# A change to a kernel

A Trainium2 kernel in raw Bass. Each change is traced through the code before it is run; then its result is given, and at the end why.

## The inputs

From the reference program:

~~~python
D_MODEL = 2048
BATCH = 1
SEQ = 256
DEPTH = 1
DEC_BATCH = 8
DEC_SEQ = 1
PAST_LEN = 2048
PAGE_SIZE = 128
F32 = jnp.float32
HEAD_DIM = 128
RET_HEADS = D_MODEL // (2 * HEAD_DIM)
NSA_HEADS = D_MODEL // (2 * HEAD_DIM)
NSA_KV_HEADS = 2
RET_W = RET_HEADS * HEAD_DIM
NSA_W = NSA_HEADS * HEAD_DIM
KV_W = NSA_KV_HEADS * HEAD_DIM
MIX_W = RET_W + NSA_W
RET_CHUNK = 128
RET_ROPE_THETA = 10000.0
ROPE_THETA = 500000.0
ROT_DIM = HEAD_DIM // 4
CMP_BLOCK = 64
SEL_TOPK = 16
WINDOW = 512
WIN_Q_BLOCK = 128
SEL_Q_BLOCK = 64
N_GROUPS = 4
EXPERTS_PER_GROUP = 8
N_EXPERTS = N_GROUPS * EXPERTS_PER_GROUP
EXPERT_TOPK = 2
D_EXPERT = 512
MOE_BLOCK = 128
LN_EPS = 1e-5
GN_EPS = 1e-5
NEG = -1e30
DEEPNORM_ALPHA = (2 * DEPTH) ** 0.25
DEEPNORM_BETA = (8 * DEPTH) ** -0.25
SPLITS = (RET_W, RET_W, RET_W, RET_W, NSA_W, KV_W, KV_W, KV_W, KV_W, KV_W, KV_W, NSA_HEADS * 3)
IN_W = sum(SPLITS)
kernel_name = 'retnet_nsa_hymba_hmoe_deepnorm_step'
~~~

The reference program's inputs, by name, type and shape:

~~~text
x_prompt: float32 [1, 256, 2048]
x_sample: float32 [8, 1, 2048]
cache_cmp_k: float32 [1, 160, 128, 2, 128]
cache_cmp_v: float32 [1, 160, 128, 2, 128]
cache_sel_k: float32 [1, 160, 128, 2, 128]
cache_sel_v: float32 [1, 160, 128, 2, 128]
cache_win_k: float32 [1, 8, 512, 2, 128]
cache_win_v: float32 [1, 8, 512, 2, 128]
state_ret: float32 [1, 8, 8, 128, 128]
page_table: int32 [8, 16]
w_in: float32 [1, 2048, 6680]
w_cmp_k: float32 [1, 64, 128]
w_cmp_v: float32 [1, 64, 128]
ret_gn_g: float32 [1, 1024]
w_o: float32 [1, 2048, 2048]
ln1_g: float32 [1, 2048]
ln1_b: float32 [1, 2048]
w_group: float32 [1, 2048, 4]
b_group: float32 [1, 4]
w_expert: float32 [1, 2048, 32]
b_expert: float32 [1, 32]
w_gate: float32 [1, 32, 2048, 512]
w_up: float32 [1, 32, 2048, 512]
w_down: float32 [1, 32, 512, 2048]
ln2_g: float32 [1, 2048]
ln2_b: float32 [1, 2048]
~~~

## The kernel

This version passes the check below. Parts that the changes do not touch are left out, as marked.

~~~python
from contextlib import ExitStack
import numpy as np
import concourse.bass as bass
from concourse import mybir
F32 = mybir.dt.float32
I32 = mybir.dt.int32
ALU = mybir.AluOpType
F32R = mybir.dt.float32r
ACT = mybir.ActivationFunctionType
AX_X = mybir.AxisListType.X
P = 128
D = 2048
KT = D // P
NP_TOK, NS_TOK = 256, 8
T = NP_TOK + NS_TOK
TOK = ((0, 128), (128, 128), (256, 8))
DH = 128
H = 8
KV = 2
# ... lines 20 to 24 left out
CHUNK = 512
PAST, PAGE, CB = 2048, 128, 64
NPAGE = PAST // PAGE
NBLK = PAST // CB
WIN = 512
TOPK = 16
NG, EPG, NE, DE = 4, 8, 32, 512
BS = 64
MAXB = NE + (2 * T - NE) // BS + 1
SCALE = DH ** -0.5
# ... lines 35 to 43 left out
    at, places = 0, {}
# ... lines 45 to 60 left out
    two = lambda a: np.concatenate([a[:P], a[P:]], 1)
# ... lines 62 to 101 left out
class Counter:
    def __init__(self, eng, sem):
        self.eng, self.sem, self.base, self.k, self.i, self.per = eng, sem, 0, 0, None, 0
    def enter(self, i, per):
        self.base, self.k, self.i, self.per = self.base + self.k, 0, i, per
# ... lines 107 to 111 left out
    def link(self, ins):
        ins.then_inc(self.sem, 1)
        self.k += 1
        self.eng.wait_ge(self.sem, self.value())
class Memory:
    pass
def view(base, first, *dims):
    v = base[:, first:first + int(np.prod(dims))]
    if len(dims) == 1:
        return v
    names = "abcd"[:len(dims)]
    return v.rearrange(f"p ({' '.join(names)}) -> p {' '.join(names)}", **dict(zip(names, dims)))
class Taker:
    def __init__(self, base, first, end):
        self.base, self.at, self.end = base, first, end
    def __call__(self, *dims):
        v = view(self.base, self.at, *dims)
        self.at += int(np.prod(dims))
        assert self.at <= self.end, (self.at, self.end)
        return v
# ... lines 132 to 141 left out
RING, PROJ, XT0 = 0, 20480, 33840
WORK = XT0 + KT * T
# ... lines 144 to 146 left out
END = 52040
KEEP = 700
def phase_a(nc, a, o, m, sem):
    arena, ps, proj, xt, cst = m.arena, m.ps, m.proj, m.xt, m.cst
    ring = view(arena, RING, 8, 4, CHUNK)
    work = Taker(arena, WORK, KVC)
    gath = work(16, KV * DH)
    wsl = work(16, DH)
    sst = work(2, CHUNK)
    w_gl = m.small(KT, NGL)
# ... lines 157 to 162 stand in the diff
    gl_ready = sem("gl_ready")
    acc_free = sem("acc_free")
    s_out = [sem("s_out0"), sem("s_out1")]
    rows_in, rows_ready = sem("rows_in"), sem("rows_ready")
    gathered, gath_free = sem("gathered"), sem("gath_free")
    wsl_in, wsl_free = sem("wsl_in"), sem("wsl_free")
    w_in = a["w_in"].rearrange("(k p) n -> p k n", p=P)
    with nc.Block() as block:
        @block.sync
        def _(sp):
            sp.dma_start(xt, a["x_t"].rearrange("p (k t) -> p k t", k=KT)).then_inc(loaded, 16)
            with sp.Fori(0, 6) as i:
                for j in range(8):
                    sp.wait_ge(w_free, i * 8 + (j + 1))
                    cols = i * 1024 + (j // 4) * 512
                    sp.dma_start(ring[:, j], w_in[:, (j % 4) * 4:(j % 4) * 4 + 4, bass.ds(cols, CHUNK)]
                                 ).then_inc(w_full[j], 16)
            for j in range(4):
                sp.wait_ge(w_free, 48 + j + 1)
                sp.dma_start(ring[:, j], w_in[:, j * 4:j * 4 + 4, 12 * CHUNK:13 * CHUNK]).then_inc(w_full[j], 16)
        @block.tensor
        def _(pe):
            pe.sem_inc(w_free, 8)
            pe.wait_ge(loaded, 16)
            def chunk(u, banks_free, full):
                pe.wait_ge(acc_free, banks_free)
                for j in range(4 * u, 4 * u + 4):
                    pe.wait_ge(w_full[j], full)
# ... lines 191 to 208 left out
        def _(act):
            act.sem_inc(acc_free, 6)
            act.dma_start(cst[:, 0:a["const_p"].shape[1]], a["const_p"]).then_inc(consts_in, 16)
            act.dma_start(w_gl, a["w_gl"].rearrange("p (k n) -> p k n", k=KT)).then_inc(consts_in, 16)
            for t in (0, 1):
                act.dma_start(m.wrep[t * CB:(t + 1) * CB, 0, :], a["w_cmp_k"]).then_inc(consts_in, 16)
                act.dma_start(m.wrep[t * CB:(t + 1) * CB, 1, :], a["w_cmp_v"]).then_inc(consts_in, 16)
            def read_out(u, ready, col, n, sample_to):
# ... lines 217 to 220 left out
                for t in (0, 1):
                    nc.scalar.copy(proj[:, t, col], ps[:, 3 * u + t, 0:n]).then_inc(acc_free, 1)
                nc.scalar.copy(sst[0:NS_TOK, u, 0:n], ps[0:NS_TOK, 3 * u + 2, 0:n]).then_inc(acc_free, 1)
                act.wait_ge(acc_free, 6 + 3 * ready)
                act.dma_start(sample_to, sst[0:NS_TOK, u, 0:n]).then_inc(s_out[u], 16)
# ... lines 226 to 231 left out
            read_out(0, 13, slice(12 * CHUNK, 13 * CHUNK), CHUNK, m.ps_w)
            read_out(1, 14, slice(GL, IN_W), NGL, m.ps_g)
            for u in (0, 1):
                act.wait_ge(s_out[u], 112)
        @block.gpsimd
        def _(pool):
            for g in (0, 1):
# ... lines 239 to 244 stand in the diff
                for quarter in range(4):
                    pool.wait_ge(wsl_free, 4 * kind + quarter + 1)
                    pool.dma_start(wsl, a[("w_cmp_k", "w_cmp_v")[kind]][quarter * 16:quarter * 16 + 16, :]
                                   .unsqueeze(0).broadcast_to([P, 16, DH])).then_inc(wsl_in, 16)
                    for g in (0, 1):
                        n += 1
                        pool.wait_ge(gath_free, n)
                        pool.indirect_dma_start(
                            out=gath.rearrange("p a b -> p (a b)"), out_offset=None,
                            in_=a[("cmp_k", "cmp_v")[kind]],
                            in_offset=bass.IndirectOffsetOnAxis(ap=gather_row[:, 4 * g + quarter:4 * g + quarter + 1], axis=0),
                        ).then_inc(gathered, 16)
# ... lines 257 to 265 stand in the diff
            done.link(v.memset(m.pooled, 0.0))
            n = 0
            for kind in (0, 1):
                for quarter in range(4):
                    v.wait_ge(wsl_in, 16 * (4 * kind + quarter + 1))
                    for g in (0, 1):
                        n += 1
                        v.wait_ge(gathered, 16 * n)
                        x4 = gath.rearrange("p j (k d) -> p j k d", k=KV)
                        done.link(v.tensor_tensor(x4, x4, wsl.unsqueeze(2).broadcast_to([P, 16, KV, DH]), ALU.mult))
                        for w in (8, 4, 2, 1):
                            done.link(v.tensor_tensor(gath[:, 0:w], gath[:, 0:w], gath[:, w:2 * w], ALU.add))
# ... lines 278 to 283 stand in the diff
    c_ = lambda n, r=P: cst[0:r, CP[n][0]:CP[n][0] + CP[n][1]]
    kt = m.small(2, KV, NP_TOK)
    kc4 = m.small(KV, 4)
    vc4 = m.small(KV * DH)
    gates = m.small(2, NGL)
    mean, var = m.small(2, H), m.small(2, H)
    mx, nm, sm, rc = (m.small(2, 3) for _ in range(4))
    k_out = m.small(H, DH)
# ... lines 292 to 300 left out
    cw = view(arena, WORK + 5760, 2, 2, KV * DH)
    n_w = Taker(arena, WORK, WORK + 5760)
    q_stage, q_t = n_w(2, 2, P), n_w(2, P)
    prob = n_w(2, 516)
    prob_t, prob_c = n_w(2, 512), n_w(256)
    zero = n_w(KV * DH)
# ... lines 307 to 313 stand in the diff
        @block.sync
        def _(sp):
            for n, (out, col) in enumerate((("p_ck", CK), ("p_cv", CV), ("p_sk", SK), ("p_sv", SV))):
                if n == 0:
                    sp.wait_ge(S["b_roped"], 3)
                sp.dma_start(o[out].rearrange("a b (t p) k d -> p (a b t) (k d)", p=P), proj[:, :, col:col + KV * DH]
                             ).then_inc(S["b_stored"], 16)
            for out, col in (("p_wk", WK), ("p_wv", WV)):
                rows = o[out].rearrange("a b (t p) k d -> p (a b t) (k d)", p=P)
                sp.dma_start(rows[:, 2:4, :], proj[:, :, col:col + KV * DH]).then_inc(S["b_stored"], 16)
                sp.wait_ge(S["zero_ready"], 1)
                for t in (0, 1):
                    sp.dma_start(rows[:, t, :], zero).then_inc(S["b_stored"], 16)
# ... lines 327 to 332 stand in the diff
            A.activation(gates, proj[:, :, GL:IN_W], ACT.Sigmoid).then_inc(S["b_gates"], 1)
            act.wait_ge(S["b_roped"], 2)
            with act.Fori(0, H) as h:
                act.wait_ge(S["r_t"], h + 1)
                A.copy(stage[:, 0:2, :], proj[:, :, bass.ds(h * DH + RQ, DH)])
                A.copy(stage[:, 2:4, :], proj[:, :, bass.ds(h * DH + RK, DH)]).then_inc(S["r_staged"], 1)
            A.activation(proj[:, :, RG:RG + 1024], proj[:, :, RG:RG + 1024], ACT.Silu).then_inc(S["b_silu"], 1)
            act.dma_start(gn, a["gn_g"].broadcast_to([P, H * DH])).then_inc(S["gn_in"], 16)
            act.wait_ge(S["gn_var"], 1)
            A.activation(var, var, ACT.Sqrt, bias=c_("eps"), scale=1.0 / DH).then_inc(S["gn_std"], 1)
            for br in (0, 1):
                act.wait_ge(S["kt_t"], 1)
                A.copy(kt[:, br], ps[:, 5 + br, :].rearrange("p (k t) -> p k t", k=KV)).then_inc(S["kt_in"], 1)
            act.wait_ge(S["c4_ready"], 1)
            A.copy(kc4, ps[:, 7, 0:8].rearrange("p (k b) -> p k b", k=KV)).then_inc(S["c4_in"], 1)
            A.copy(vc4[0:4, :], ps[0:4, 7, 256:512]).then_inc(S["c4_in"], 1)
# ... lines 349 to 352 left out
            with act.Fori(0, G) as g:
                for kv in range(KV):
                    head = g * DH + (NQ + kv * G * DH)
                    A.copy(q_stage[:, kv], proj[:, :, bass.ds(head, DH)]).then_inc(S["n_staged"], 1)
                    act.wait_ge(S["n_max"], g * 2 + kv + 1)
# ... lines 358 to 362 left out
                    last.then_inc(S["n_exp"], 1)
                    act.wait_ge(S["n_pt"], g * 2 + kv + 1)
                    A.copy(prob_t[:, 0], ps[:, 4, :]).then_inc(S["n_ev"], 1)
                    act.wait_ge(S["n_o"], g * 2 + kv + 1)
                    A.copy(xt[:, bass.ds(g + (H + kv * G), 1), 0:256], ps[:, 7, 0:256].unsqueeze(1)
                           ).then_inc(S["n_out"], 1)
        @block.vector
        def _(v):
# ... lines 371 to 376 left out
            v.sem_inc(S["b_roped"], 1)
            rope(v, done, by_head(RK, H), cr, sr, scratch)
            done.link(v.tensor_scalar(proj[:, :, RK:RV], proj[:, :, RK:RV], RET_SCALE, None, ALU.mult))
            v.sem_inc(S["b_roped"], 1)
            for n, col in ((H, NQ), (KV, CK), (KV, SK), (KV, WK)):
                rope(v, done, by_head(col, n), cn, sn, [s[:, :, 0:n, 0:16] for s in scratch])
            v.sem_inc(S["b_roped"], 1)
# ... lines 384 to 389 left out
            with v.Fori(0, H) as h:
# ... lines 391 to 404 left out
                v.sem_inc(S["r_ev"], 1)
# ... lines 406 to 450 left out
                    v.tensor_scalar(nm, mx, -1.0, None, ALU.mult).then_inc(S["n_max"], 1)
# ... lines 452 to 460 left out
                    v.sem_inc(S["n_prob"], 1)
                    v.wait_ge(S["n_pt"], n)
                    v.tensor_copy(prob_c[0:4, :], ps[0:4, 6, 0:256])
                    v.tensor_copy(prob_t[:, 1], ps[:, 5, :]).then_inc(S["n_ev"], 1)
# ... lines 465 to 467 left out
        def _(pe):
            ident = c_("ident")
# ... lines 470 to 515 left out
            with pe.Fori(0, G) as g:
                for kv in range(KV):
# ... lines 518 to 527 left out
                    pe.wait_ge(S["n_prob"], n)
# ... lines 529 to 532 left out
                    last.then_inc(S["n_pt"], 1)
                    pe.wait_ge(S["n_ev"], n * 2)
# ... lines 535 to 538 left out
                    pe.matmul(ps[:, 7, 0:256], vc4[0:4, kv * DH:(kv + 1) * DH], prob_c[0:4, :],
                              start=False, stop=True).then_inc(S["n_o"], 1)
                    pe.wait_ge(S["n_out"], n)
def phase_s(nc, a, o, m, sem):
    arena, ps, xt, ident = m.arena, m.ps, m.xt, m.cst[:, 0:P]
    (_, CP), (cs, CS), _ = constants()
    w = Taker(arena, PROJ, XT0)
    ct = w(cs.shape[1])
    s_ = lambda n, r=64: ct[0:r, CS[n][0]:CS[n][0] + CS[n][1]]
    rq, rk, rg, nq, gnr, kv5, kvw = (w(DH) for _ in range(7))
    v_new = w(KV * DH)
    gate = w(3)
    rs = [w(64) for _ in range(4)]
# ... lines 552 to 558 stand in the diff
    imp8, score = w(256), w(NBLK + 1)
    selrow = w(NBLK + 1)
    mx, nm, sm, rc = (w(3) for _ in range(4))
    osum, otmp, ot_r = w(DH), w(DH), w(64)
    mean, var = w(1), w(1)
    prob = view(arena, WORK, PAST + 16 + WIN)
    probs, probw = prob[0:64, 0:PAST + 8], prob[0:64, PAST + 8:PAST + 16 + WIN]
    new_cols = prob[0:64, PAST:PAST + 16]
    pt = view(arena, WORK + 2600, 23, 64)
    pown = view(arena, WORK + 4100, 2, 20, 64)
# ... lines 569 to 630 stand in the diff
            pool.wait_ge(S["s_roped_out"], 32)
            for n, out in enumerate(("s_ck", "s_cv", "s_sk", "s_sv")):
# ... lines 633 to 639 stand in the diff
            rows = lambda n: m.ps_a[n].rearrange("s (h d) -> (s h) d", d=DH)
            act.dma_start(ct, a["const_s"]).then_inc(S["s_in"], 16)
            for dst, n in ((rq, 0), (rk, 1), (rg, 3), (nq, 4), (kv5, 5)):
                act.dma_start(dst[0:64, :], rows(n)).then_inc(S["s_in"], 16)
# ... lines 644 to 649 left out
            A.activation(gate[0:64, :], gate[0:64, :], ACT.Sigmoid).then_inc(S["s_gate"], 1)
            A.activation(rg[0:64, :], rg[0:64, :], ACT.Silu).then_inc(S["s_silu"], 1)
            act.wait_ge(S["s_tr"], 1)
            A.copy(tr.rearrange("p a b -> p (a b)")[:, 0:288], ps[:, 0, 0:288]).then_inc(S["s_tr_in"], 1)
            for b in range(NS_TOK):
                act.wait_ge(S["s_st_new"], b + 1)
                act.dma_start(o["s_ret"][0, b].rearrange("h d e -> d h e"), s_new[b % 2]).then_inc(S[f"s_st_out{b % 2}"], 16)
            act.wait_ge(S["s_st_o"], 8)
            A.copy(ot_r, ps[:, 1, 0:64]).then_inc(S["s_otr"], 1)
            act.wait_ge(S["s_or"], 1)
            A.copy(osum[0:64, :], ps[0:64, 2, 0:DH]).then_inc(S["s_or_in"], 1)
# ... lines 661 to 663 left out
            act.wait_ge(S["s_ft"], 1)
            A.copy(xt[:, 0:H, NP_TOK:T], ps[:, 3, 0:64].rearrange("p (s h) -> p h s", h=H)).then_inc(S["s_ftin"], 1)
            act.wait_ge(S["s_kct"], 1)
            A.copy(kct.rearrange("p a b -> p (a b)"), ps[:, 4, :]).then_inc(S["s_kct_in"], 1)
# ... lines 668 to 678 stand in the diff
            act.wait_ge(S["s_pt"], 1)
            A.copy(pt[:, 0:8, :].rearrange("p a b -> p (a b)"), ps[:, 0, :]).then_inc(S["s_pt_in"], 1)
            A.copy(pt[:, 8:16, :].rearrange("p a b -> p (a b)"), ps[:, 1, :]).then_inc(S["s_pt_in"], 1)
            A.copy(pt[:, 16:22, :].rearrange("p a b -> p (a b)"), ps[:, 2, 0:384]).then_inc(S["s_pt_in"], 1)
            A.copy(pt[0:16, 22, :], ps[0:16, 2, 384:448]).then_inc(S["s_pt_in"], 1)
            act.wait_ge(S["s_ot"], 1)
            A.copy(xt[:, H:2 * H, NP_TOK:T], ps[:, 3, 0:64].rearrange("p (s h) -> p h s", h=H)).then_inc(S["s_fin"], 1)
            act.wait_ge(S["s_fin"], 1)
        @block.vector
        def _(v):
# ... lines 689 to 699 left out
            v.sem_inc(S["s_rot"], 1)
            v.wait_ge(S["s_tr_in"], 1)
            gam = s_("gamma", P).unsqueeze(2).broadcast_to([P, H, DH])
            for b in range(NS_TOK):
                v.wait_ge(S[f"s_st_in{b % 2}"], 32 * (b // 2 + 1))
                if b >= 2:
                    v.wait_ge(S["s_st_o"], b - 1)
# ... lines 707 to 709 left out
                v.tensor_tensor(s_new[b % 2], s_old[b % 2], v_rep[b % 2], ALU.add).then_inc(S["s_st_new"], 1)
# ... lines 711 to 716 left out
            last.then_inc(S["s_q"], 1)
# ... lines 718 to 734 left out
            v.tensor_scalar(nm[0:64, 0:1], mx[0:64, 0:1], -1.0, None, ALU.mult).then_inc(S["s_cmax"], 1)
# ... lines 736 to 738 left out
            v.tensor_scalar(prob_c[0:64, :], prob_c[0:64, :], rc[0:64, 0:1], None, ALU.mult).then_inc(S["s_cprob"], 1)
            v.wait_ge(S["s_imp"], 1)
# ... lines 741 to 743 left out
            done.link(v.memset(score[0:16, NBLK - 1:NBLK + 1], -NEG))
            other = score[0:16, :].unsqueeze(1).broadcast_to([16, NBLK + 1, NBLK + 1])
            mine = score[0:16, :].unsqueeze(2).broadcast_to([16, NBLK + 1, NBLK + 1])
            v.tensor_tensor(cmpt[0:16], other, mine, ALU.is_gt)
            done.link(v.tensor_tensor(eqt[0:16], other, mine, ALU.is_equal))
            done.link(v.tensor_tensor(eqt[0:16], eqt[0:16], s_("earlier", 16).rearrange("p (a b) -> p a b", a=NBLK + 1), ALU.mult))
            done.link(v.tensor_tensor(cmpt[0:16], cmpt[0:16], eqt[0:16], ALU.add))
            done.link(v.tensor_reduce(selrow[0:16, :], cmpt[0:16], AX_X, ALU.add))
# ... lines 752 to 762 stand in the diff
            done.link(v.memset(probw[:, 8:9], NEG))
            v.tensor_reduce(mx[0:64, 1:2], probs, AX_X, ALU.max)
            done.link(v.tensor_reduce(mx[0:64, 2:3], probw, AX_X, ALU.max))
            v.tensor_scalar(nm[0:64, 1:3], mx[0:64, 1:3], -1.0, None, ALU.mult).then_inc(S["s_max"], 1)
            v.wait_ge(S["s_exp"], 1)
            v.wait_ge(S["s_gate"], 1)
# ... lines 769 to 773 left out
            v.sem_inc(S["s_prob"], 1)
            v.wait_ge(S["s_pt_in"], 4)
            for b in range(NS_TOK):
                if b >= 2:
                    v.wait_ge(S["s_vst"], b - 1)
                v.tensor_tensor(pown[:, b % 2], pt[:, 0:20, :], s_("own_row", P)[:, 64 * b:64 * b + 64].unsqueeze(1).broadcast_to([P, 20, 64]),
                                ALU.mult).then_inc(S["s_pown"], 1)
            v.wait_ge(S["s_vst"], 8)
            half = s_("half")
            done.link(v.tensor_scalar(r64(osum), ps[0:64, 7, 0:DH], half[:, 0:1], None, ALU.mult))
            v.scalar_tensor_tensor(r64(osum), ps[0:64, 7, DH:2 * DH], half[:, 1:2], r64(osum), ALU.mult, ALU.add
                                   ).then_inc(S["s_half"], 1)
        @block.tensor
        def _(pe):
# ... lines 788 to 791 left out
            pe.transpose(ps[:, 0, 256:288], kvw[0:32, :], ident[0:32, 0:32]).then_inc(S["s_tr"], 1)
            pe.wait_ge(S["s_tr_in"], 1)
            for b in range(NS_TOK):
# ... lines 795 to 798 left out
                last.then_inc(S["s_st_o"], 1)
            pe.wait_ge(S["s_otr"], 1)
            pe.transpose(ps[0:64, 2, 0:DH], ot_r, ident).then_inc(S["s_or"], 1)
# ... lines 802 to 808 left out
            pe.wait_ge(S["s_q"], 1)
            for dst, keys in ((slice(0, 256), [kct[:, kv, :] for kv in range(KV)]),
                              (slice(256, 264), [tr[:, 3, :].rearrange("p (s x) -> p x s", x=8)[:, 4 + kv, :] for kv in range(KV)]),
                              (slice(264, 272), [tr[:, 4, 0:32].rearrange("p (s x) -> p x s", x=4)[:, kv, :] for kv in range(KV)])):
                for kv in range(KV):
                    last = pe.matmul(ps[0:64, 5, dst], q_kv[:, kv, :], keys[kv], start=(kv == 0), stop=(kv == 1))
            last.then_inc(S["s_c"], 1)
            pe.wait_ge(S["s_cprob"], 1)
            pe.matmul(ps[0:16, 6, 0:256], s_("to_kv")[0:64, :], prob_c[0:64, :], start=True, stop=True).then_inc(S["s_imp"], 1)
# ... lines 818 to 835 stand in the diff
                    src = probs[:, n * P:(n + 1) * P]
                elif n < 20:
                    src = probw[:, 8 + (n - 16) * P:8 + (n - 15) * P]
                elif n < 22:
                    src = prob_c[0:64, (n - 20) * P:(n - 19) * P]
                else:
                    src = new_cols
                rows = 16 if n == 22 else P
                last = pe.transpose(ps[0:rows, n // 8, (n % 8) * 64:(n % 8) * 64 + 64], src, id64)
            last.then_inc(S["s_pt"], 1)
            pe.wait_ge(S["s_pt_in"], 4)
            for g in (0, 1):
                pe.matmul(ps[0:64, 7, 0:256], pt[:, 20 + g, :], m.pooled[:, 1, g, :], start=(g == 0), stop=False)
            pe.matmul(ps[0:64, 7, 0:256], pt[0:16, 22, :], v_new[0:16, :], start=False, stop=False)
# ... lines 850 to 857 stand in the diff
                last.then_inc(S["s_vst"], 1)
            pe.wait_ge(S["s_half"], 1)
            pe.transpose(ps[:, 3, 0:64], osum[0:64, :], id64).then_inc(S["s_ot"], 1)
def phase_c(nc, a, o, m, sem):
    arena, ps, xt = m.arena, m.ps, m.xt
    _, _, (cr, CR) = constants()
    ring = view(arena, RING, 8, 4, CHUNK)
# ... lines 865 to 876 left out
    el, sel, c8 = sm(3, NG, EPG), sm(3, EPG), sm(3, EPG)
# ... lines 878 to 889 left out
    S = {n: sem(n) for n in names.split()}
    w_full = [sem(f"c_wfull{j}") for j in range(8)]
    w_o = a["w_o"].rearrange("(k p) n -> p k n", p=P)
    with nc.Block() as block:
        @block.sync
        def _(sp):
            for i in range(2):
                for j in range(8):
                    if i:
                        sp.wait_ge(S["c_free"], j + 1)
                    cols = i * 1024 + (j // 4) * 512
                    sp.dma_start(ring[:, j], w_o[:, (j % 4) * 4:(j % 4) * 4 + 4, cols:cols + CHUNK]).then_inc(w_full[j], 16)
            sp.wait_ge(S["c_h"], 3)
            for t, (t0, n) in enumerate(TOK):
                sp.dma_start(m.h_d[t0:t0 + n, :], h[0:n, t, :]).then_inc(S["c_hst"], 16)
            sp.wait_ge(S["c_hst"], 48)
        @block.gpsimd
        def _(pool):
            pool.dma_start(tok_id, a["tok_id"]).then_inc(S["c_tmp"], 16)
            pool.memset(zero_i, 0).then_inc(S["c_zero"], 1)
            pool.wait_ge(S["c_zero"], 1)
            pool.dma_start(m.slot_d.rearrange("(s b) o -> s (b o)", s=BS), zero_i[0:BS, :]).then_inc(S["c_zst"], 16)
            pool.wait_ge(S["c_zst"], 16)
            pool.wait_ge(S["c_tmp"], 16)
            pool.wait_ge(S["c_pos"], 1)
            for k in (0, 1):
                for t, (_, n) in enumerate(TOK):
                    pool.indirect_dma_start(out=m.slot_d, out_offset=bass.IndirectOffsetOnAxis(ap=m.pos[0:n, k, t:t + 1], axis=0),
                                            in_=tok_id[0:n, t:t + 1], in_offset=None).then_inc(S["c_scat"], 16)
            pool.wait_ge(S["c_scat"], 96)
            pool.dma_start(m.slot_tok[0:BS, :], m.slot_d.rearrange("(b s) o -> s (b o)", s=BS),
                           allow_slow_non_contiguous=True).then_inc(S["c_slot"], 16)
            pool.wait_ge(S["c_slot"], 16)
# ... lines 923 to 1038 left out
        def _(pe):
# ... lines 1040 to 1052 left out
            ident = r_("ident")
# ... lines 1054 to 1074 left out
def phase_d(nc, a, o, m, sem):
    ps = m.ps
    ident = m.cr[:, 0:P]
    stack = ExitStack()
    def own(name, *dims, dt=F32):
        return stack.enter_context(nc.sbuf_tensor(name, [P, *dims], dt))
# ... lines 1081 to 1091 left out
    S = {n: sem(n) for n in names.split()}
    full = [sem(f"d_full{j}") for j in range(ring)]
# ... lines 1094 to 1096 left out
    with nc.Block() as block:
# ... lines 1098 to 1100 left out
        def _(sp):
            n_blocks = filled(sp)
            with sp.Fori(0, MAXB) as b:
                with sp.If(b < n_blocks):
                    e = sp.value_load(m.btab[0:1, bass.ds(b, 1)], min_val=0, max_val=NE - 1)
                    for j in range(12):
                        sp.wait_ge(S["d_split"], b * 12 + (j + 1))
                        to = raw[:, j % ring]
                        if j < 8:
                            src = (wg, wu)[j % 2][e, :, 4 * (j // 2):4 * (j // 2) + 4, :]
                            sp.dma_start(to.rearrange("p (k f) -> p k f", k=4), src).then_inc(full[j % ring], 16)
                        else:
                            sp.dma_start(to, wd[e, :, j - 8, :]).then_inc(full[j % ring], 16)
        @block.gpsimd
        def _(pool):
            n_blocks = filled(pool)
            def fetch():
                pool.indirect_dma_start(out=xg[0:BS, :], out_offset=None, in_=m.h_d,
                                        in_offset=bass.IndirectOffsetOnAxis(ap=m.cur_tok[0:BS, :], axis=0)).then_inc(S["d_xg"], 16)
            pool.tensor_copy(m.cur_tok[0:BS, :], m.slot_tok[0:BS, 0:1]).then_inc(S["d_xgfree"], 1)
            pool.wait_ge(S["d_xgfree"], 1)
            fetch()
            with pool.Fori(0, MAXB - 1) as b:
                with pool.If(b < n_blocks):
                    pool.wait_ge(S["d_xt"], b + 1)
                    pool.tensor_copy(m.cur_tok[0:BS, :], m.slot_tok[0:BS, bass.ds(b + 1, 1)]).then_inc(S["d_xgfree"], 1)
                    pool.wait_ge(S["d_xgfree"], b + 2)
                    pool.sem_inc(S["d_seen"], 1)
                    fetch()
# ... lines 1130 to 1213 left out
        def _(pe):
# ... lines 1215 to 1224 left out
            with pe.Fori(0, MAXB) as b:
                with pe.If(b < n_blocks):
# ... lines 1227 to 1242 left out
                    pe.sem_inc(S["d_seen"], 1)
# ... lines 1244 to 1251 left out
    arena = m.make_arena()
# ... lines 1253 to 1255 left out
    S.update({n: sem(n) for n in "f_in f_g0 f_g1 f_mv f_std f_o f_st".split()})
    with nc.Block() as block:
        @block.gpsimd
        def _(pool):
            for k, dst in enumerate((y1, y2)):
                for t, (_, n) in enumerate(TOK):
                    pool.indirect_dma_start(out=dst[0:n, t, :], out_offset=None, in_=m.y_d,
                                            in_offset=bass.IndirectOffsetOnAxis(ap=m.pos[0:n, k, t:t + 1], axis=0)).then_inc(S[f"f_g{k}"], 16)
        @block.vector
        def _(v):
            done = m.dve
            v.wait_ge(S["f_in"], 80)
            v.wait_ge(S["f_g0"], 48)
            v.wait_ge(S["f_g1"], 48)
            for t, (_, n) in enumerate(TOK):
                done.link(v.tensor_scalar(h[0:n, t], h[0:n, t], ALPHA, None, ALU.mult))
                for k, yk in enumerate((y1, y2)):
                    done.link(v.scalar_tensor_tensor(h[0:n, t], yk[0:n, t], m.gate_w[0:n, k, t:t + 1], h[0:n, t], ALU.mult, ALU.add))
                for c in range(4):
                    last = v.bn_stats(stats[0:n, t, c, :], h[0:n, t, c * CHUNK:(c + 1) * CHUNK])
                done.link(last)
                v.bn_aggr(agg[0:n, t, :], stats[0:n, t].rearrange("p a b -> p (a b)")).then_inc(S["f_mv"], 1)
            for t, (_, n) in enumerate(TOK):
                v.wait_ge(S["f_std"], t + 1)
                done.link(v.reciprocal(rstd[0:n, t:t + 1], rstd[0:n, t:t + 1]))
                done.link(v.tensor_scalar(h[0:n, t], h[0:n, t], agg[0:n, t, 0:1], rstd[0:n, t:t + 1], ALU.subtract, ALU.mult))
                done.link(v.tensor_tensor(h[0:n, t], h[0:n, t], ln[0:n, 0], ALU.mult))
                v.tensor_tensor(h[0:n, t], h[0:n, t], ln[0:n, 1], ALU.add).then_inc(S["f_o"], 1)
        @block.scalar
        def _(act):
            for n, src in enumerate((a["ln2_g"], a["ln2_b"])):
                act.dma_start(ln[:, n, :], src.broadcast_to([P, D])).then_inc(S["f_in"], 16)
            for t, (t0, n) in enumerate(TOK):
                act.dma_start(h[0:n, t, :], m.h_d[t0:t0 + n, :]).then_inc(S["f_in"], 16)
            for t, (_, n) in enumerate(TOK):
                act.wait_ge(S["f_mv"], t + 1)
                nc.scalar.activation(rstd[0:n, t:t + 1], agg[0:n, t, 1:2], ACT.Sqrt, bias=m.cr[0:n, P:P + 1]).then_inc(S["f_std"], 1)
            for t, (t0, n) in enumerate(TOK):
                act.wait_ge(S["f_o"], t + 1)
                dst = o["y_s"].rearrange("a b d -> (a b) d") if t == 2 else o["y_p"][0, t0:t0 + n, :]
                act.dma_start(dst, h[0:n, t, :]).then_inc(S["f_st"], 16)
            act.wait_ge(S["f_st"], 48)
def trunk(nc, a, o, upto=9):
    with ExitStack() as ctx:
# ... lines 1300 to 1302 left out
        m.make_arena = lambda: ctx.enter_context(nc.sbuf_tensor("arena_f", [P, 26000], F32))
        m.arena = arena_stack.enter_context(nc.sbuf_tensor("arena", [P, END], F32))
        m.ps = ctx.enter_context(nc.psum_tensor("ps", [P, 8, 512], F32))
        def sem(name):
            return ctx.enter_context(nc.semaphore(name))
        def dram(name, shape, dt=F32):
            return nc.dram_tensor(name, shape, dt).ap()
        m.proj = view(m.arena, PROJ, 2, IN_W)
        m.xt = view(m.arena, XT0, KT, T)
        m.pooled = view(m.arena, KVC, 2, 2, KV * DH)
        m.cst = view(m.arena, CONST, 2064)
        m.small = Taker(m.arena, MISC, END)
        m.wrep = m.small(2, DH)
# ... lines 1316 to 1322 stand in the diff
        m.slot_d = dram("slot_token", (MAXB * BS, 1), I32)
        keep = Taker(keep_t, 0, KEEP)
        m.cr = keep(constants()[2][0].shape[1])
        m.slot_tok, m.btab, m.cur_tok = keep(MAXB).bitcast(I32), keep(MAXB + 1).bitcast(I32), keep(1).bitcast(I32)
        m.pos = keep(6).bitcast(I32).rearrange("p (k t) -> p k t", k=2)
        m.gate_w = keep(2, 3)
        m.dve_done, m.act_done = sem("dve_done"), sem("act_done")
# ... lines 1330 to 1345 left out
def host_layout(i):
    f = np.ascontiguousarray
    i = {k: np.asarray(v) for k, v in i.items()}
    (cp, _), (cs, _), (cr, _) = constants()
    x = np.concatenate([i["x_prompt"].reshape(NP_TOK, D), i["x_sample"].reshape(NS_TOK, D)], 0)
    tiles = lambda w: f(w.reshape(KT, P, -1).transpose(1, 0, 2).reshape(P, -1))
    p = np.arange(P)[:, None]
    q = np.arange(4)[None]
# ... lines 1354 to 1365 stand in the diff
        "w_r": tiles(np.concatenate([i["w_group"][0], i["w_expert"][0]], 1)),
        "b_r": np.concatenate([i["b_group"], i["b_expert"]], 1),
        "w_gate": i["w_gate"][0], "w_up": i["w_up"][0], "w_down": i["w_down"][0],
# ... lines 1369 to 1380 left out
~~~

## The check

Each version is built for the chip and then run in the instruction-level simulator with its race detector on. The run must end, and the outputs must be finite and agree with the reference within bounds. A version can fail by a data race, a semaphore race, a deadlock, NaN or inf, wrong values, a read of memory that it has not written, or a refusal by the build. The simulator fills memory that was never written with NaN and refuses most reads of bytes that still belong to an earlier tile. The race detector takes semaphore waits and drains, with what follows from them, as order. Queue order serves between TensorE's matmuls and transposes, except in the row-tile case below; on another engine it does not order a compute instruction's write after an earlier compute instruction's read, whatever the distance. It also counts as data races, when nothing orders them, two engines on one PSUM bank and 32-partition quadrant, reads included; two matmuls from different row tiles of one tiling mode into one bank and quadrant; and two Pool instructions in which different Q7 cores both read or both write the same 16 partitions, the cores being counted from each operand's start partition. A wait on an engine's compute instruction covers its earlier compute instructions. Most reads of SBUF or PSUM bytes last written under another tensor's name are refused, padding included.

## Change 1, to the kernel above

~~~diff
--- before.py
+++ after.py
@@ -157,6 +157,7 @@
     page_of = m.small(2).bitcast(I32)
     half_of = m.small(8).bitcast(I32)
     gather_row = m.small(8).bitcast(I32)
+    eighth = m.small(NS_TOK).bitcast(I32)
     loaded, consts_in = sem("loaded"), sem("consts_in")
     w_full = [sem(f"w_full{j}") for j in range(8)]
     w_free = sem("w_free")
@@ -239,6 +240,10 @@
                 src = a["page_table"][4 * g:4 * g + 4, :].rearrange("s n -> (s n)").unsqueeze(1).unsqueeze(2)
                 pool.dma_start(page_of[:, g:g + 1], src.broadcast_to([64, 2, 1])).then_inc(rows_in, 16)
             pool.dma_start(half_of[:, 0:8], a["half_of"]).then_inc(rows_in, 16)
+            for s in range(NS_TOK):
+                pool.dma_start(m.seq_row[:, s:s + 1], a["page_table"][s].unsqueeze(1).unsqueeze(2).broadcast_to([NPAGE, 8, 1])
+                               ).then_inc(rows_in, 16)
+            pool.dma_start(eighth, a["eighth_of"]).then_inc(rows_in, 16)
             pool.wait_ge(rows_ready, 1)
             n = 0
             for kind in (0, 1):
@@ -257,9 +262,11 @@
         @block.vector
         def _(v):
             done = m.dve = Counter(v, m.dve_done)
-            v.wait_ge(rows_in, 48)
+            v.wait_ge(rows_in, 16 * (4 + NS_TOK))
             pages = page_of.unsqueeze(2).broadcast_to([P, 2, 4])
             done.link(v.tensor_scalar(gather_row.rearrange("p (g q) -> p g q", g=2), pages, 8, None, ALU.mult))
+            done.link(v.tensor_scalar(m.seq_row, m.seq_row, 8, None, ALU.mult))
+            done.link(v.tensor_tensor(m.seq_row, m.seq_row, eighth, ALU.add))
             v.tensor_tensor(gather_row, gather_row, half_of, ALU.add).then_inc(rows_ready, 1)
             v.sem_inc(wsl_free, 1)
             v.sem_inc(gath_free, 1)
@@ -278,6 +285,9 @@
                         done.link(v.tensor_tensor(m.pooled[:, kind, g], m.pooled[:, kind, g], gath[:, 0], ALU.add))
                         v.sem_inc(gath_free, 1)
                     v.sem_inc(wsl_free, 1)
+def fetch_pages(pool, a, m, name, b):
+    return pool.indirect_dma_start(out=m.pages[b % 4].rearrange("p a b -> p (a b)"), out_offset=None, in_=a[name],
+                                   in_offset=bass.IndirectOffsetOnAxis(ap=m.seq_row[:, b:b + 1], axis=0))
 def phase_b(nc, a, o, m, sem):
     arena, ps, proj, xt, cst = m.arena, m.ps, m.proj, m.xt, m.cst
     _, CP = constants()[0]
@@ -307,7 +317,7 @@
     names = (
         "b_roped b_gates b_silu r_staged r_kdec r_t r_qkt r_att r_s r_ev r_o r_done r_done_h gn_in "
         "gn_var gn_std gn_out f_t f_free kt_t kt_in cw_ready c4_ready c4_in n_staged n_t n_qt n_s "
-        "n_max n_exp n_prob n_pt n_ev n_o n_out b_stored zero_ready ")
+        "n_max n_exp n_prob n_pt n_ev n_o n_out b_stored zero_ready k_ahead win_moved ")
     S = {n: sem(n) for n in names.split()}
     V = nc.vector
     with nc.Block() as block:
@@ -327,6 +337,16 @@
             sp.wait_ge(S["r_done"], 1)
             sp.dma_start(o["p_ret"].rearrange("a b h d e -> d (a b h) e"), k_out).then_inc(S["b_stored"], 16)
             sp.wait_ge(S["b_stored"], 16 * 11)
+        @block.gpsimd
+        def _(pool):
+            for b in range(4):
+                fetch_pages(pool, a, m, "sel_k", b).then_inc(S["k_ahead"], 16)
+                pool.dma_start(m.windows[:, b, :], a["win_k"][b].rearrange("(p j) c -> p (j c)", j=4)).then_inc(S["k_ahead"], 16)
+            for out, src in (("s_wk", "win_k"), ("s_wv", "win_v")):
+                rows = o[out].rearrange("a s t k d -> (a s) t (k d)")
+                pool.dma_start(rows[:, 0:WIN - 1, :], a[src][:, 1:WIN, :]).then_inc(S["win_moved"], 16)
+            pool.wait_ge(S["k_ahead"], 128)
+            pool.wait_ge(S["win_moved"], 32)
         @block.scalar
         def _(act):
             A = nc.scalar
@@ -552,7 +572,6 @@
     tr = w(5, 64)
     q_kv = w(KV, 64)
     q_own = w(NS_TOK, KV, 64)
-    q_st = w(4, KV, 64)
     kct = w(KV, KV * P)
     prob_c = w(256)
     sel = w(NBLK + 1)
@@ -569,62 +588,42 @@
     assert 4100 + 2560 <= 7168
     cmpt = view(arena, WORK, NBLK + 1, NBLK + 1)
     eqt = view(arena, WORK + 1100, NBLK + 1, NBLK + 1)
-    st_w = Taker(arena, RING, PROJ)
-    s_old, s_new = [st_w(H, DH) for _ in (0, 1)], [st_w(H, DH) for _ in (0, 1)]
-    v_rep = [st_w(H, DH) for _ in (0, 1)]
-    pages = [view(arena, RING + 4096 * n, NPAGE, KV * DH) for n in range(4)]
-    windows = view(arena, RING + 16384, 4, 2 * WIN)
+    s_old, s_new = [w(H, DH) for _ in (0, 1)], [w(H, DH) for _ in (0, 1)]
+    v_rep = [w(H, DH) for _ in (0, 1)]
+    keys_t = view(arena, WORK + 4100, 4, CHUNK)
+    pages, windows = m.pages, m.windows
     names = (
         "s_in s_rot s_tr s_tr_in s_roped_out s_st_in0 s_st_in1 s_st_new s_st_o s_st_out0 s_st_out1 "
         "s_otr s_or s_or_in s_var s_std s_silu s_gated s_ft s_ftin s_q s_kct s_kct_in s_c s_cexp "
-        "s_cmax s_cprob s_imp s_rank s_selb s_wfull s_kdone s_qst s_max s_exp s_prob s_pt s_pt_in "
-        "s_pown s_half s_ot s_fin s_page_in s_gate s_cpout s_vst ")
+        "s_cmax s_cprob s_imp s_rank s_selb s_kdone s_turned s_keys0 s_keys1 s_scored s_max s_exp s_prob s_pt s_pt_in "
+        "s_pown s_half s_ot s_fin s_gate s_cpout s_vst ")
     S = {n: sem(n) for n in names.split()}
     k_full = [sem(f"s_kfull{n}") for n in range(4)]
     v_full = [sem(f"s_vfull{n}") for n in range(4)]
+    kw_full = [sem(f"s_kwfull{n}") for n in range(4)]
+    vw_full = [sem(f"s_vwfull{n}") for n in range(4)]
     with nc.Block() as block:
         @block.sync
         def _(sp):
-            sp.dma_start(m.page_tab[0:1, :], a["page_table"].rearrange("s n -> (s n)").unsqueeze(0)).then_inc(S["s_page_in"], 16)
-            sp.wait_ge(S["s_page_in"], 16)
             for b in range(NS_TOK):
                 if b >= 2:
                     sp.wait_ge(S["s_st_new"], b - 1)
                 sp.dma_start(s_old[b % 2], a["state"][b].rearrange("h d e -> d h e")).then_inc(S[f"s_st_in{b % 2}"], 16)
                 sp.dma_start(v_rep[b % 2].rearrange("p h d -> p (h d)"), m.ps_a[2, b:b + 1, :].broadcast_to([P, H * DH])
                              ).then_inc(S[f"s_st_in{b % 2}"], 16)
-            sp.wait_ge(S["s_st_o"], 8)
+            for b in range(4, NS_TOK):
+                sp.wait_ge(S["s_kdone"], b - 3)
+                sp.dma_start(windows[:, b % 4, :], a["win_k"][b].rearrange("(p j) c -> p (j c)", j=4)).then_inc(kw_full[b % 4], 16)
+            for b in range(NS_TOK):
+                if b < 4:
+                    sp.wait_ge(S["s_kdone"], b + 5)
+                else:
+                    sp.wait_ge(S["s_vst"], b - 3)
+                sp.dma_start(windows[:, b % 4, :], a["win_v"][b].rearrange("(p j) c -> p (j c)", j=4)).then_inc(vw_full[b % 4], 16)
             sp.wait_ge(S["s_st_out0"], 64)
             sp.wait_ge(S["s_st_out1"], 64)
-            for full, src, wsrc, used in ((k_full, "sel_kt", "win_kt", "s_kdone"), (v_full, "sel_v", "win_v", "s_vst")):
-                if full is v_full:
-                    sp.wait_ge(S["s_kdone"], 8)
-                for i in range(2):
-                    for u in range(4):
-                        if i:
-                            sp.wait_ge(S[used], u + 1)
-                        with sp.Fori(0, NPAGE) as page:
-                            phys = sp.value_load(m.page_tab[0:1, bass.ds(page + (4 * i + u) * NPAGE, 1)],
-                                                 min_val=0, max_val=a["sel_v"].shape[0] - 1)
-                            if full is k_full:
-                                sp.dma_start(pages[u][:, bass.ds(page, 1), :], a[src][phys].rearrange("d k t -> d (k t)").unsqueeze(1)
-                                             ).then_inc(full[u], 16)
-                            else:
-                                sp.dma_start(pages[u][:, bass.ds(page, 1), :], a[src][phys].unsqueeze(1)).then_inc(full[u], 16)
-                    if i:
-                        sp.wait_ge(S[used], 4)
-                    if full is k_full:
-                        wsrc_v = a[wsrc][4 * i:4 * i + 4].rearrange("s d k t -> d s (k t)")
-                        sp.dma_start(windows, wsrc_v).then_inc(S["s_wfull"], 16)
-                    else:
-                        for u in range(4):
-                            sp.dma_start(windows[:, u, :].rearrange("p (j c) -> p j c", j=4),
-                                         a[wsrc][4 * i + u].rearrange("(j p) c -> p j c", p=P)).then_inc(S["s_wfull"], 16)
         @block.gpsimd
         def _(pool):
-            for out, src in (("s_wk", "win_k"), ("s_wv", "win_v")):
-                rows = o[out].rearrange("a s t k d -> (a s) t (k d)")
-                pool.dma_start(rows[:, 0:WIN - 1, :], a[src][:, 1:WIN, :]).then_inc(S["s_cpout"], 16)
             pool.wait_ge(S["s_rot"], 1)
             pool.dma_start(m.kv5_d.rearrange("s x d -> (s x) d"), kv5[0:64, :]).then_inc(S["s_roped_out"], 16)
             pool.dma_start(m.kvw_d.rearrange("s x d -> (s x) d"), kvw[0:32, :]).then_inc(S["s_roped_out"], 16)
@@ -633,7 +632,16 @@
                 pool.dma_start(o[out].rearrange("a s t k d -> (a s t) k d"), m.kv5_d[:, 2 * n:2 * n + 2, :]).then_inc(S["s_cpout"], 16)
             for n, out in enumerate(("s_wk", "s_wv")):
                 pool.dma_start(o[out][0, :, WIN - 1, :, :], m.kvw_d[:, 2 * n:2 * n + 2, :]).then_inc(S["s_cpout"], 16)
-            pool.wait_ge(S["s_cpout"], 128)
+            for b in range(4, NS_TOK):
+                pool.wait_ge(S["s_kdone"], b - 3)
+                fetch_pages(pool, a, m, "sel_k", b).then_inc(k_full[b % 4], 16)
+            for b in range(NS_TOK):
+                if b < 4:
+                    pool.wait_ge(S["s_kdone"], b + 5)
+                else:
+                    pool.wait_ge(S["s_vst"], b - 3)
+                fetch_pages(pool, a, m, "sel_v", b).then_inc(v_full[b % 4], 16)
+            pool.wait_ge(S["s_cpout"], 96)
         @block.scalar
         def _(act):
             A = nc.scalar
@@ -668,11 +676,11 @@
             act.wait_ge(S["s_cmax"], 1)
             A.activation(prob_c[0:64, :], prob_c[0:64, :], ACT.Exp, bias=nm[0:64, 0:1], accum_out=sm[0:64, 0:1]
                          ).then_inc(S["s_cexp"], 1)
-            act.wait_ge(S["s_q"], 1)
-            for b in range(NS_TOK):
-                if b >= 4:
-                    act.wait_ge(S["s_kdone"], b - 3)
-                A.copy(q_st[:, b % 4], q_own[:, b]).then_inc(S["s_qst"], 1)
+            for n in range(5 * NS_TOK):
+                act.wait_ge(S["s_turned"], 2 * n + 1)
+                if n >= 2:
+                    act.wait_ge(S["s_scored"], 2 * n - 3)
+                A.copy(keys_t[:, n % 2], ps[:, 6, :]).then_inc(S["s_keys0"], 1)
             act.wait_ge(S["s_max"], 1)
             A.activation(probs, probs, ACT.Exp, bias=nm[0:64, 1:2], accum_out=sm[0:64, 1:2])
             A.activation(probw, probw, ACT.Exp, bias=nm[0:64, 2:3], accum_out=sm[0:64, 2:3]).then_inc(S["s_exp"], 1)
@@ -752,11 +760,16 @@
             v.tensor_scalar(selrow[0:16, :], selrow[0:16, :], float(TOPK), None, ALU.is_lt).then_inc(S["s_rank"], 1)
             v.wait_ge(S["s_selb"], 1)
             done.link(v.tensor_scalar(sel[0:64, :], ps[0:64, 6, 256:256 + NBLK + 1], 1.0, -NEG, ALU.subtract, ALU.mult))
+            for n in range(5 * NS_TOK):
+                v.wait_ge(S["s_turned"], 2 * n + 2)
+                if n >= 2:
+                    v.wait_ge(S["s_scored"], 2 * n - 2)
+                v.tensor_copy(keys_t[:, 2 + n % 2], ps[:, 7, :]).then_inc(S["s_keys1"], 1)
             v.wait_ge(S["s_kdone"], 8)
             for c in range(4):
-                v.scalar_tensor_tensor(probs[:, c * 512:(c + 1) * 512].rearrange("p (b t) -> p b t", t=CB),
-                                       ps[0:64, c, :].rearrange("p (b t) -> p b t", t=CB), SCALE,
-                                       sel[0:64, 8 * c:8 * c + 8].unsqueeze(2).broadcast_to([64, 8, CB]), ALU.mult, ALU.add)
+                by_block = lambda t: t.rearrange("p (j b r) -> p j b r", j=4, r=4)
+                v.scalar_tensor_tensor(by_block(probs[:, c * 512:(c + 1) * 512]), by_block(ps[0:64, c, :]), SCALE,
+                                       sel[0:64, 0:NBLK].unsqueeze(1).unsqueeze(3).broadcast_to([64, 4, NBLK, 4]), ALU.mult, ALU.add)
             v.scalar_tensor_tensor(probs[:, PAST:PAST + 8], ps[0:64, 5, 256:264], SCALE, s_("own_add"), ALU.mult, ALU.add)
             v.scalar_tensor_tensor(probw[:, 0:8], ps[0:64, 5, 264:272], SCALE, s_("own_add"), ALU.mult, ALU.add)
             done.link(v.tensor_scalar(probw[:, 8:8 + WIN], ps[0:64, 4, :], SCALE, None, ALU.mult))
@@ -818,18 +831,29 @@
             pe.wait_ge(S["s_rank"], 1)
             pe.matmul(ps[0:64, 6, 256:256 + NBLK + 1], s_("from_kv", 16), selrow[0:16, :], start=True, stop=True).then_inc(S["s_selb"], 1)
             pe.wait_ge(S["s_ftin"], 1)
-            for b in range(NS_TOK):
-                u, i = b % 4, b // 4
-                pe.wait_ge(S["s_qst"], b + 1)
-                pe.wait_ge(k_full[u], 16 * NPAGE * (i + 1))
-                pe.wait_ge(S["s_wfull"], 16 * (i + 1))
-                for kv in range(KV):
-                    for c in range(4):
-                        keys = pages[u][:, 4 * c:4 * c + 4, kv * P:(kv + 1) * P]
-                        pe.matmul(ps[0:64, c, :], q_st[:, u, kv, :], keys, start=(b == 0 and kv == 0), stop=(b == 7 and kv == 1))
-                    last = pe.matmul(ps[0:64, 4, :], q_st[:, u, kv, :], windows[:, u, kv * WIN:(kv + 1) * WIN],
-                                     start=(b == 0 and kv == 0), stop=(b == 7 and kv == 1))
-                last.then_inc(S["s_kdone"], 1)
+            pe.wait_ge(S["s_selb"], 1)
+            def turn(n):
+                b, c, kv = n // 10, n // 2 % 5, n % 2
+                if b >= 4 and c == 0 and kv == 0:
+                    pe.wait_ge(k_full[b % 4], 16)
+                if b >= 4 and c == 4 and kv == 0:
+                    pe.wait_ge(kw_full[b % 4], 16)
+                if n >= 2:
+                    pe.wait_ge(S[f"s_keys{kv}"], n // 2)
+                for j in range(4):
+                    rows = pages[b % 4][:, 4 * c + j, :] if c < 4 else windows[:, b % 4, j * KV * DH:(j + 1) * KV * DH]
+                    last = pe.transpose(ps[:, 6 + kv, j * P:(j + 1) * P], rows[:, kv * DH:(kv + 1) * DH], ident)
+                last.then_inc(S["s_turned"], 1)
+            turn(0)
+            for n in range(10 * NS_TOK):
+                b, c, kv = n // 10, n // 2 % 5, n % 2
+                if n + 1 < 10 * NS_TOK:
+                    turn(n + 1)
+                pe.wait_ge(S[f"s_keys{kv}"], n // 2 + 1)
+                last = pe.matmul(ps[0:64, c, :], q_own[:, b, kv, :], keys_t[:, 2 * kv + n // 2 % 2], start=(b == 0 and kv == 0),
+                                 stop=(b == 7 and kv == 1)).then_inc(S["s_scored"], 1)
+                if n % 10 == 9:
+                    pe.sem_inc(S["s_kdone"], 1)
             pe.wait_ge(S["s_prob"], 1)
             for n in range(23):
                 if n < 16:
@@ -850,8 +874,8 @@
             for b in range(NS_TOK):
                 u, i = b % 4, b // 4
                 pe.wait_ge(S["s_pown"], b + 1)
-                pe.wait_ge(v_full[u], 16 * NPAGE * (i + 1))
-                pe.wait_ge(S["s_wfull"], 32 + 64 * (i + 1))
+                pe.wait_ge(v_full[u], 16 * (i + 1))
+                pe.wait_ge(vw_full[u], 16 * (i + 1))
                 for n in range(20):
                     vals = pages[u][:, n, :] if n < 16 else windows[:, u, (n - 16) * 256:(n - 15) * 256]
                     last = pe.matmul(ps[0:64, 7, 0:256], pown[:, b % 2, n, :], vals, start=False, stop=(b == 7 and n == 19))
@@ -1316,7 +1340,9 @@
         m.ps_a = dram("sample_proj", (6, NS_TOK, 1024))
         m.ps_w = dram("sample_proj_w", (NS_TOK, 512))
         m.ps_g = dram("sample_proj_g", (NS_TOK, NGL))
-        m.page_tab = m.small(P).bitcast(I32)
+        m.seq_row = m.small(NS_TOK).bitcast(I32)
+        m.pages = [view(m.arena, RING + 4096 * n, NPAGE, KV * DH) for n in range(4)]
+        m.windows = view(m.arena, RING + 16384, 4, 2 * WIN)
         m.kv5_d = dram("sample_kv", (NS_TOK, 8, DH))
         m.kvw_d = dram("sample_kvw", (NS_TOK, 4, DH))
         m.h_d, m.y_d = dram("h_rows", (T, D)), dram("y_rows", (MAXB * BS, D))
@@ -1354,12 +1380,12 @@
     half = np.tile(4 * (p % 2) + q, (1, 2)).astype(np.int32)
     return {
         "x": x, "tok_id": (np.arange(P)[:, None] + P * np.arange(3)[None]).astype(np.int32), "x_t": tiles(f(x.T)), "const_p": cp, "const_s": cs, "const_r": cr, "half_of": half,
+        "eighth_of": np.tile(p % 8, (1, NS_TOK)).astype(np.int32),
         "page_table": i["page_table"],
         "w_in": i["w_in"][0], "w_gl": tiles(i["w_in"][0][:, GL:]),
         "w_cmp_k": i["w_cmp_k"][0], "w_cmp_v": i["w_cmp_v"][0],
         "cmp_k": i["cache_cmp_k"].reshape(-1, 16 * KV * DH), "cmp_v": i["cache_cmp_v"].reshape(-1, 16 * KV * DH),
-        "sel_kt": f(i["cache_sel_k"][0].transpose(0, 3, 2, 1)), "sel_v": i["cache_sel_v"][0].reshape(-1, PAGE, KV * DH),
-        "win_kt": f(i["cache_win_k"][0].transpose(0, 3, 2, 1)),
+        "sel_k": i["cache_sel_k"].reshape(-1, 16 * KV * DH), "sel_v": i["cache_sel_v"].reshape(-1, 16 * KV * DH),
         "win_k": i["cache_win_k"][0].reshape(NS_TOK, WIN, KV * DH), "win_v": i["cache_win_v"][0].reshape(NS_TOK, WIN, KV * DH),
         "state": i["state_ret"][0], "gn_g": i["ret_gn_g"], "gn_rows": f(np.broadcast_to(i["ret_gn_g"].reshape(1, H, DH), (8, H, DH)).reshape(64, DH)),
         "w_o": i["w_o"][0], "ln1_g": i["ln1_g"], "ln1_b": i["ln1_b"], "ln2_g": i["ln2_g"], "ln2_b": i["ln2_b"],
~~~

### Trace

1. Hunks in order.
 - Phase a: new `eighth`; eight page-table DMAs into `m.seq_row` and one into `eighth`; `rows_in` wait changes from 48 to 16 * 12; two Vector ops on `m.seq_row`.
 - `fetch_pages`: an indirect gather into `m.pages[b % 4]`.
 - Phase b: semaphores `k_ahead`, `win_moved`; a Pool block prefetching pages and windows 0 to 3 and moving the window outputs.
 - Phase s layout: `q_st` removed; `s_old`, `s_new`, `v_rep` move from RING to the PROJ Taker; `keys_t` at WORK + 4100.
 - Phase s semaphores: `s_wfull`, `s_qst`, `s_page_in` go; `s_turned`, `s_keys0`, `s_keys1`, `s_scored`, `s_kwfull*`, `s_vwfull*` come.
 - Sync and Pool: new fetch loops, `s_cpout` down to 96.
 - ACT and Vector: 40 evacuations each, from PSUM banks 6 and 7; the mask add uses a (j b r) order.
 - PE: `turn` transposes into banks 6 and 7, matmuls into banks 0 to 4; the value loop waits on `vw_full`.
 - Trunk and host: `seq_row`, `pages`, `windows`, `eighth_of`, `sel_k`, `sel_v`.

2. Does the index load add up? `rows_in` gets 2 + 1 + 8 + 1 = 12 DMAs, 192, and the wait is `16 * (4 + NS_TOK)` = 192, the full count. Partition p receives page p // 8, times 8, plus `p % 8`. A `sel_k` row is 16 tokens, and a 128-token page is 8 rows, so partition p holds tokens 16p to 16p + 15. The two Vector ops are linked, each waiting on the one before. This closes.

3. Are prefetched bytes safe in phase b? Pages occupy columns 0 to 16383 and windows 16384 to 20479, below PROJ at 20480. Phase a's ring has the same bytes, but its matmuls belong to the preceding Block. Printed phase b buffers lie at WORK, PROJ, XT0, CONST or in `m.small`; lines 292 to 300 are left out, so their place is not shown. `k_ahead` gets 4 * 2 * 16 = 128 and is waited in full.

4. Does the moved state fit? The Taker has 33840 - 20480 = 13360 columns. The six state buffers take 6144. The other printed takers come to roughly 4300 without `ct` (`q_own` 1024, `kct` 512, the seven rows 896, `tr` 320 among them). The width of `ct` is left out; its visible parts, `earlier` of 1089 and `own_row` of 512, leave over a thousand columns for the remainder. No exact total can be formed.

5. Are the refills counted correctly? For b = 4 the Pool waits `s_kdone` >= 1, fetches, and `turn(40)` waits `k_full[0]` >= 16. For values with b = 0 the wait is `s_kdone` >= 5, after batch 4 left slot 0; for b = 7 it is `s_vst` >= 4. Value waits are `16 * (i + 1)`, that is 16, then 32 for i = 1, and the second fetch is issued only after `s_vst` shows the first consumed. No two DMAs on one of these semaphores overlap. The K pages are read by transposes, and at n = 9 PE has waited `s_keys0` >= 5 and `s_keys1` >= 5, so all of batch 0's transposes have been evacuated before the increment. This use closes.

6. Do the rotating key slots work? ACT for n = 2 writes `keys_t[:, 0]` after `s_scored` >= 1, the matmul that used slot 0. Vector for n = 2 waits >= 2 before slot 2. PE at n = 4 reads `2 * 0 + 2 % 2` = slot 0. `turn(2)` waits `s_keys0` >= 1 before bank 6 is rewritten; `turn(3)` waits `s_keys1` >= 1 for bank 7. The last trip, n = 79, needs `s_keys1` >= 40, and Vector makes 40 increments. ACT's last wait, `s_turned` >= 79, is met by `turn(78)`. No cycle appears.

7. Does the column order match the mask? Bank c column j * 128 + p holds token 16p + 4c + j, whose 64-token block is p // 4. The view `p (j b r)` with r = 4 takes p = 4b + r, so `sel[:, b]` lands correctly. Bank 4 column 0 is token 0 of the window, where `probw[:, 8:9]` is masked. This closes.

8. Who last uses bank 6 before `turn(0)`? PE writes `ps[0:64, 6, 256:256 + NBLK + 1]` and increments `s_selb`. Vector then does `v.wait_ge(S["s_selb"], 1)` and reads those 33 columns into `sel`. PE goes on with `pe.wait_ge(S["s_ftin"], 1)` and the new `pe.wait_ge(S["s_selb"], 1)`, then `turn(0)`. With n = 0 none of its three conditions holds, so there is no further wait; four transposes write `ps[:, 6, 0:512]`, columns 256 to 288 included.

9. Does anything order Vector's read before that write? `s_selb` is PE's own increment; it releases both engines at the same moment. `s_ftin` comes from ACT's copy of bank 3, an earlier stage. `s_rank` precedes the matmul. The `done.link` after the read increments `dve_done`, which no printed line before `turn(0)` makes PE wait on. The first Vector-made wait is `s_keys1` in the loop, after `turn(0)` and `turn(1)`. The read and the write share bytes in bank 6, quadrants 0 and 1, unordered. The Trainium skill says a TensorE write and a VectorE read in one bank and quadrant at once is a collision, not arbitrated. The removed code wrote only banks 0 to 4 here.

10. Does `s_kdone` cover the last scores? It is now `pe.sem_inc(S["s_kdone"], 1)`, a separate instruction after the matmul, whose own completion goes to `s_scored`. The Trainium skill warns that the sequencer waits only for dispatch, so such an increment is no completion signal. Vector waits `s_kdone` >= 8 and reads banks 0 to 4. Its own last `s_scored` wait is 76, at n = 39, so matmuls 77 to 80 into bank 4 are not covered. That is a second unordered pair, later in time.

11. The riskiest places rank thus: the bank 6 overlap of step 9 comes first and lacks an order on every schedule; the bank 4 read of step 10 follows. No build refusal or hang showed earlier. The expected outcome is a race report on PSUM bank 6 between Vector's `sel` read and the first transposes.

Verdict before the run: it fails with a data race (chance of passing: 4 in 100).

### Result

The version was refused by the build.

~~~text
AssertionError: scalar_tensor_tensor: in1 lowers to [[52040, 64], [0, 4], [1, 32], [0, 4]], which has 3 free dimensions of more than one element; the compiler back end takes at most two besides the partition dimension (contiguous dimensions merge: slice or rearrange the operand so that they do, or issue one scalar_tensor_tensor per outer index) (the compiler back end: "ScalarTensorTensor instruction requires 2D or 3D inputs")
  line 1404, in kernel: trunk(nc, a, o)
  line 1364, in trunk: phase(nc, a, o, m, take)
  line 695, in phase_s: @block.vector
  line 771, in _: v.scalar_tensor_tensor(by_block(probs[:, c * 512:(c + 1) * 512]), by_block(ps[0:64, c, :]), SCALE,
~~~

## Trying a fix

The build refuses `in1` of the `scalar_tensor_tensor` at line 771. `sel[0:64, 0:NBLK]` is broadcast to [64, 4, NBLK, 4], so its free dimensions are [0, 4], [1, 32] and [0, 4]. Three remain, since a zero step cannot merge with its neighbour, and two are allowed. The change set this off by replacing the [64, 8, CB] mask with `by_block` in (j b r) order. The order matches the 16-token gather and must stay, so each instruction has to cover one `j`: 128 columns against a [64, NBLK, 4] mask. No other printed `scalar_tensor_tensor` has that shape. The refusal hid the two unordered pairs of steps 9 and 10. PE needs a signal from Vector after the `sel` read, and `s_kdone` needs the completion of matmul `n`; both are mended here.

~~~diff
--- before.py
+++ after.py
@@ -761,4 +761,5 @@
             v.wait_ge(S["s_selb"], 1)
             done.link(v.tensor_scalar(sel[0:64, :], ps[0:64, 6, 256:256 + NBLK + 1], 1.0, -NEG, ALU.subtract, ALU.mult))
+            v.sem_inc(S["s_rank"], 1)
             for n in range(5 * NS_TOK):
                 v.wait_ge(S["s_turned"], 2 * n + 2)
@@ -768,7 +769,9 @@
             v.wait_ge(S["s_kdone"], 8)
             for c in range(4):
-                by_block = lambda t: t.rearrange("p (j b r) -> p j b r", j=4, r=4)
-                v.scalar_tensor_tensor(by_block(probs[:, c * 512:(c + 1) * 512]), by_block(ps[0:64, c, :]), SCALE,
-                                       sel[0:64, 0:NBLK].unsqueeze(1).unsqueeze(3).broadcast_to([64, 4, NBLK, 4]), ALU.mult, ALU.add)
+                by_block = lambda t: t.rearrange("p (b r) -> p b r", r=4)
+                for j in range(4):
+                    v.scalar_tensor_tensor(by_block(probs[:, c * 512 + j * P:c * 512 + (j + 1) * P]),
+                                           by_block(ps[0:64, c, j * P:(j + 1) * P]), SCALE,
+                                           sel[0:64, 0:NBLK].unsqueeze(2).broadcast_to([64, NBLK, 4]), ALU.mult, ALU.add)
             v.scalar_tensor_tensor(probs[:, PAST:PAST + 8], ps[0:64, 5, 256:264], SCALE, s_("own_add"), ALU.mult, ALU.add)
             v.scalar_tensor_tensor(probw[:, 0:8], ps[0:64, 5, 264:272], SCALE, s_("own_add"), ALU.mult, ALU.add)
@@ -832,5 +835,5 @@
             pe.matmul(ps[0:64, 6, 256:256 + NBLK + 1], s_("from_kv", 16), selrow[0:16, :], start=True, stop=True).then_inc(S["s_selb"], 1)
             pe.wait_ge(S["s_ftin"], 1)
-            pe.wait_ge(S["s_selb"], 1)
+            pe.wait_ge(S["s_rank"], 2)
             def turn(n):
                 b, c, kv = n // 10, n // 2 % 5, n % 2
@@ -854,4 +857,5 @@
                                  stop=(b == 7 and kv == 1)).then_inc(S["s_scored"], 1)
                 if n % 10 == 9:
+                    pe.wait_ge(S["s_scored"], n + 1)
                     pe.sem_inc(S["s_kdone"], 1)
             pe.wait_ge(S["s_prob"], 1)
~~~

Each mask operand now has free dimensions [1, 32] and [0, 4], and sixteen instructions cover the same 2048 columns. The second `s_rank` increment follows Vector's linked read, and Vector reaches it only after PE's first `s_rank` wait, so it neither races nor closes a cycle. PE's `s_scored` wait needs only issued matmuls. What remains is a phase b buffer in left-out lines 292 to 300 that may share the prefetched bytes, and any refusal in the tensor block, not yet built. A pass is more likely than not. Chance of passing: 76 in 100.

The patched version passed the check.

The run confirms that the build takes the mask with two free dimensions and that the outputs agree; the patched version was not run on a chip. Covering one `j` per instruction is one way and not the only one: fixing `r` instead also leaves the mask two free dimensions, and the other operands at most two. The try's doubt about the phase b buffers rests on lines 292 to 300, which are left out; the check found no fault there, but the printed code does not show where those buffers lie. The patch cures the refusal. The `s_rank` and `s_scored` hunks were not tested alone, so the run does not prove either needed. PE now waits for its own matmul at every tenth trip. Only Vector's score read needs that completion, so a Vector wait on `s_scored` would do.

## Why change 1 failed

The rule comes from the message: after contiguous dimensions merge, a `scalar_tensor_tensor` operand may keep at most two free dimensions of more than one element. The other two operands escape, because `by_block` only splits a contiguous run of columns, which merges again. The replaced code used `unsqueeze(2).broadcast_to([64, 8, CB])`, two free dimensions, and that protected it.

On a chip. The build refuses this version, so no program exists and nothing reaches a chip.

The trace in hindsight. Step 7 closed too early. Its column mapping is right, but it did not count the dimensions of the broadcast mask as an instruction operand. Step 11 then ranked a race first and said no build refusal showed, though the build comes before any run.

Step 10 also misplaces writes: of matmuls 77 to 80, the first two (n = 76, 77) have c = 38 % 5 = 3 and go to bank 3; only the last two go to bank 4. The first two are also covered: Vector's last `s_turned` wait is for 80, which `turn(79)` raises, and PE issues `turn(79)` after matmul n = 77. Only the last two, both into bank 4, are left uncovered.

The two orders found missing in steps 9 and 10 do lack a wait in the printed code; no run shows that the detector would report them. The patched version has both: PE waits `s_rank` >= 2, raised after Vector's linked read, and waits `s_scored` >= n + 1 before it raises `s_kdone`.

To carry over. When a change gives an operand of `scalar_tensor_tensor` a new view, by a broadcast or otherwise, write out each operand's step and count pairs, merge the contiguous ones, and count the free dimensions of more than one element that are left; more than two is refused by the build, before any race can show.
